# A change to a kernel

A Trainium2 kernel in raw Bass. Each change is traced through the code before it is run; then its result is given, and at the end why.

## The inputs

From the reference program:

~~~python
D_MODEL = 1024
BATCH = 1
SEQ = 512
DEPTH = 2
N_MIXERS = 2
N_HGRN_LAYERS = (DEPTH + 1) // 2
N_ATTN_LAYERS = DEPTH // 2
HGRN_EXPAND = 128
HGRN_HEADS = D_MODEL // HGRN_EXPAND
HGRN_KEY_DIM = HGRN_EXPAND
HGRN_VAL_DIM = D_MODEL // HGRN_HEADS
HGRN_QK_WIDTH = HGRN_HEADS * HGRN_KEY_DIM
HGRN_V_WIDTH = HGRN_HEADS * HGRN_VAL_DIM
HGRN_IN_WIDTH = 2 * HGRN_QK_WIDTH + 2 * HGRN_V_WIDTH
HGRN_CHUNK = 64
ATTN_HEAD_DIM = 128
DILATED_GROUPS = ((128, 1), (512, 4), (2048, 16))
HEADS_PER_GROUP = 4
N_GROUPS = len(DILATED_GROUPS)
ATTN_HEADS = HEADS_PER_GROUP * N_GROUPS
ATTN_WIDTH = ATTN_HEADS * ATTN_HEAD_DIM
ROPE_THETA = 10000.0
D_FF = ((8 * D_MODEL // 3 + 255) // 256) * 256
NORM_EPS = 1e-6
DEPTH_2 = 1
D_RNN = D_MODEL
RG_HEADS = 4
RG_BLOCK = D_RNN // RG_HEADS
RG_C = 8.0
CONV4_WIDTH = 4
D_CONV = D_MODEL
CONV3_WIDTH = 3
D_FF_2 = ((8 * D_MODEL + 3 * 256 - 1) // (3 * 256)) * 256
PLE_DIM = 256
EPS = 1e-6
W_IN = sum(IN_SPLITS)
_drawn_inputs = setup_inputs
def setup_inputs(seed=0):
    out = dict(first_inputs(seed))
    for name, value in second_inputs(seed + 1).items():
        if name != "x":
            out[name + "_2"] = value
    return out
def setup_inputs(seed=0):
    import zlib
    import numpy as np
    out = dict(_drawn_inputs(seed))
    spreads = {}
    factors = {'hgrn_out_norm': 3.08,
     'b_rg_r_2': 61.482,
     'b_rg_i_2': 32.893,
     'g_ple_2': 7.301,
     'norm_ffn': 3.586,
     'attn_w_qkv': 3.229,
     'attn_w_out': 3.226}
    for name, (base, spread) in spreads.items():
        noise = np.random.default_rng([zlib.crc32(name.encode()), seed]).standard_normal(out[name].shape)
        drawn = base * np.exp(spread * noise) if base else spread * noise
        out[name] = __import__('jax').numpy.asarray(drawn.astype(out[name].dtype))
    for name, factor in factors.items():
        out[name] = (out[name] * factor).astype(out[name].dtype)
    return out
~~~

## The kernel

This version passes the check below. Parts that the changes do not touch are left out, as marked.

~~~python
from contextlib import ExitStack
import numpy as np
import concourse.bass as bass
from concourse import mybir
F32 = mybir.dt.float32
F32R = mybir.dt.float32r
U8 = mybir.dt.uint8
ALU = mybir.AluOpType
ACT = mybir.ActivationFunctionType
AX_X = mybir.AxisListType.X
P = 128
S = 512
DM = 1024
KC = DM // P
DFF = 2816
FT = DFF // P
TT = S // P
# ... lines 18 to 49 left out
    return first
def group_plan():
    at, first = 0, {}
    for name, n in (("f", 4), ("q", 4), ("i", 4), ("g", 4), ("hgrn_out", 4),
                    ("up0", FT), ("down0", 4),
                    ("a0", 6), ("a1", 4), ("a2", 4), ("v1", 2), ("v2", 2), ("attn_out", 4),
                    ("up1", FT), ("down1", 4),
                    ("rx", 4), ("cx", 8), ("rg", 8), ("bg", 8), ("yg", 8), ("rg_out", 4),
                    ("up2", FT), ("down2", 4), ("ple", 4), ("gate", 4)):
        first[name] = at
        at += n
    return first
SQ0 = [KC * m for m in range(5)] + [KC * (m + 1) for m in range(5, 8)]
# ... lines 63 to 68 stand in the diff
STEPS = len(LEVELS) + 1
def mixer_order():
    f, q, i, g = PAN["f"], PAN["q"], PAN["i"], PAN["g"]
    order = [f, q, i, i + 1, i + 2, i + 3]
    for k in range(1, PAIRS):
        order += [f + k, q + k, g + k - 1]
    return order + [g + PAIRS - 1]
MIX = mixer_order()
HOUT = len(MIX)
def at_f(p):
    return 6 + 3 * (p - 1) if p else 0
def at_q(p):
    return at_f(p) + 1
def at_g(p):
    return 8 + 3 * p if p < PAIRS - 1 else HOUT - 1
class Chain:
    def __init__(self, eng, sem):
        self.eng, self.sem, self.base, self.k, self.i, self.per = eng, sem, 0, 0, None, 0
# ... lines 87 to 101 left out
        self.base += self.per * n
        self.k, self.i = 0, None
FIRST_CUTS = (0, 2, 4, KC)
FAC_LO = 32
def build(nc, wall, x_t, p_t, vecs_d, ident_d, cs_d, lmask_d, amask_d, sel_d, out_t):
    with ExitStack() as ctx:
        UNIT = 4 * S
        def sb(name, shape, dt=F32):
            return ctx.enter_context(nc.sbuf_tensor(name, shape, dt))
        def sem(name):
            return ctx.enter_context(nc.semaphore(name))
        h = sb("h", [P, KC, S])
        raw = sb("raw", [P, 2, PANEL])
# ... lines 115 to 121 stand in the diff
        ssq2 = sb("ssq2", [P, S])
# ... lines 123 to 129 stand in the diff
        lb = sb("lb", [P, 6, KC])
        spl = sb("spl", [P, 6, KC])
        lmask = sb("lmask", [P, len(LEVELS) + 1, P], U8)
        amask = sb("amask", [P, 4, P])
        region["sel"] = (nc.sbuf_base + 31) // 32 * 32
        sel = sb("sel", [P, GH, P])
        mst = sb("mst", [P, AH, TT])
        lst = sb("lst", [P, AH, TT])
        cols = sb("cols", [P, 8, TT])
        k_endt, state = (t[:, 0:3 * P].rearrange("p (c d) -> p c d", d=P) for t in (ssq, ssq2))
        sb("pad", [P, 16])
        region["u"] = (nc.sbuf_base + 31) // 32 * 32
        sb("region_u", [P, 2 * KC * S])
        region["a"] = (nc.sbuf_base + 31) // 32 * 32
        sb("region_a", [P, 2 * FT * S])
        def place(name, where, unit, shape, dt=F32):
            return nc.alloc_sbuf_tensor_at(name, shape, dt, offset=region[where] + int(unit * UNIT))
# ... lines 147 to 174 left out
        fac = place("fac", "a", 36, [P, 3, S], F32R)
        trow = place("trow", "a", 39, [GH, S])
        x4 = place("x4", "a", 0, [P, KC, S])
        x4_hi = place("x4_hi", "a", 8, [P, KC, S], F32R)
        x4_lo = place("x4_lo", "a", 16, [P, KC, S], F32R)
        rr = place("rr", "a", 24, [P, KC, S])
        cc = place("cc", "a", 32, [P, KC, S])
        m2 = place("m2", "a", 8, [P, KC, S])
        m_hi = place("m_hi", "a", 8, [P, KC, S], F32R)
        m_lo = place("m_lo", "a", 16, [P, KC, S], F32R)
        asq = place("asq", "a", 40, [P, 2, S])
        gel = place("gel", "a", 42, [P, 2, S])
# ... lines 187 to 192 stand in the diff
        MS = PB[4]
        def pair(g):
            return PB[2 * (g % 2)], PB[2 * (g % 2) + 1]
        def token_bank(n_th, t):
            return PB[6 + t] if n_th == 0 and t < 2 else PB[4 + t] if n_th == 2 and t >= 2 else PB[t]
        raw_loaded = [sem("raw_loaded0"), sem("raw_loaded1")]
        x_loaded = [sem(f"x_loaded{j}") for j in range(KC // 2)]
        vecs_loaded = sem("vecs_loaded")
        p_loaded = sem("p_loaded")
        const_loaded = sem("const_loaded")
        cs_loaded = sem("cs_loaded")
        out_stored = sem("out_stored")
        hi_ready = sem("hi_ready")
        lo_ready = sem("lo_ready")
        panel_done = sem("panel_done")
        group_free = sem("group_free")
        consts_ready = sem("consts_ready")
        waits_apart = sem("waits_apart")
        act_chain = sem("act_chain")
        dve_chain = sem("dve_chain")
        masks_ready = sem("masks_ready")
# ... lines 214 to 219 stand in the diff
        rstd_ready = sem("rstd_ready")
        gains_joined = sem("gains_joined")
        first_loaded = [sem(f"first_loaded{n}") for n in range(len(FIRST_CUTS) - 1)]
        x0_loaded = sem("x0_loaded")
        first_hi = sem("first_hi")
        first_lo = sem("first_lo")
        uhi_ready = sem("uhi_ready")
        u_ready = sem("u_ready")
        sgin_ready = sem("sgin_ready")
        sg_ready = sem("sg_ready")
        r4_ready = sem("r4_ready")
        t5_ready = sem("t5_ready")
# ... lines 232 to 241 left out
        bin_ready = sem("bin_ready")
        yin_ready = sem("yin_ready")
        act_ready = sem("act_ready")
        fsig_ready = sem("fsig_ready")
        lev_done = sem("lev_done")
        lev_free = sem("lev_free")
        qdec_ready = sem("qdec_ready")
        kend_ready = sem("kend_ready")
        decay_made = sem("decay_made")
        ket_done = sem("ket_done")
        ket_ready = sem("ket_ready")
        kv_done = sem("kv_done")
# ... lines 254 to 259 stand in the diff
        oh_ready = sem("oh_ready")
        rot_ready = sem("rot_ready")
        v_ready = sem("v_ready")
        qk_ready = sem("qk_ready")
        s_done = sem("s_done")
        max_ready = sem("max_ready")
        p_ready = sem("p_ready")
        pt_done = sem("pt_done")
        pt_ready = sem("pt_ready")
        pv_done = sem("pv_done")
        oraw_ready = sem("oraw_ready")
        mrows_done = sem("mrows_done")
        sums_ready = sem("sums_ready")
# ... lines 273 to 306 left out
        side_done = sem("side_done")
# ... lines 308 to 338 left out
        def level_bank(l):
            return PB[5 + l % 2]
# ... lines 341 to 344 left out
        def tail_bank(hd):
            return PB[5] if hd == HG - 1 else PB[7]
        def root_bank(hd):
            return PB[6] if hd == HG - 1 else MS
        def key_bank(hd):
            return PB[hd - 1] if hd >= HG - 2 else tail_bank(hd)
# ... lines 351 to 358 left out
        def score_bank(hd):
            return PB[5] if hd < GH else PB[5 + hd % 2]
        def turn_bank(hd):
            return PB[7] if hd < GH or hd % 2 == 0 else MS
        def weigh_bank(hd):
            return PB[7] if hd < GH else PB[(4, 5, 6, 7, 2, 3, 2, 3)[hd - GH]]
        def factor_bank(hd):
            return PB[(5, 6, 7, 4)[hd % 4]]
# ... lines 367 to 370 left out
        def row_bank(g):
            t = PB[5 + g][0:GH, :]
# ... lines 373 to 375 left out
        def lrow(g):
            return ssq[0:GH, :] if g == 2 else sq[0:GH, g, :]
# ... lines 378 to 381 left out
        def rg_banks(q):
            return [PB[n] for n in ((4, 5), (6, 7), (0, 1), (2, 3))[q]]
        def tokens(t):
            return slice(t * S // 2, (t + 1) * S // 2)
        def part_bank(t, c):
            return PB[5 + c] if t else pair(GRP["gate"] + 3)[c]
        def sum_bank(t):
            return PB[7] if t else MS
        def ple_banks(q):
            return (PB[5], PB[6]) if q == 2 else pair(GRP["ple"] + q)
        def rx_banks(t):
            return [PB[n] for n in ((0, 1), (2, 3), (6, 7), (4, 5))[t]]
        block = ctx.enter_context(nc.Block())
        @block.sync
        def _(sp):
# ... lines 397 to 434 left out
            sp.dma_start(un[:], p_t.rearrange("(k p) s -> p k s", p=P)).then_inc(p_loaded, 16)
# ... lines 436 to 450 left out
        def _(pool):
            def lo(p, s, i=None):
                q = p if i is None else i * 2 + p
                pool.wait_ge(hi_ready, q + 1)
                for k in range(PANEL // S):
                    c = slice(k * S, (k + 1) * S)
                    ins = nc.gpsimd.tensor_tensor(w_lo[:, s, c], raw[:, s, c], w_hi[:, s, c].bitcast(F32),
                                                  ALU.subtract)
# ... lines 459 to 466 left out
            def lo_piece(p, a, b):
# ... lines 468 to 470 left out
                for k in range(a, b):
                    c = slice(k * S, (k + 1) * S)
                    ins = nc.gpsimd.tensor_tensor(w_lo[:, s, c], raw[:, s, c], w_hi[:, s, c].bitcast(F32), ALU.subtract)
# ... lines 474 to 490 left out
            nc.gpsimd.memset(ones[:], 1.0).then_inc(consts_ready, 1)
            nc.gpsimd.memset(sel[:], 0.0).then_inc(consts_ready, 1)
            for k in range(4):
# ... lines 494 to 496 left out
                nc.gpsimd.tensor_tensor(w_lo[:, 0, c], raw[:, 0, c], w_hi[:, 0, c].bitcast(F32), ALU.subtract)\
# ... lines 498 to 500 left out
            pool.wait_ge(sum_added, 6)
# ... lines 502 to 507 left out
            for p in range(PAIRS):
# ... lines 509 to 513 left out
                if p < PAIRS - 1:
# ... lines 515 to 535 left out
        def _(act):
            ch = Chain(act, act_chain)
            def af(out, in_, func, **k):
                return nc.scalar.activation(out, in_, func, **k)
            def conv(p, i=None, step=2):
# ... lines 541 to 548 left out
                af(w_hi[:, s, :], raw[:, s, :], ACT.Copy).then_inc(hi_ready, 1)
            def squares(m, j):
# ... lines 551 to 553 left out
                for a in range(2 if m == TWIN else 1):
                    n = SQ0[m] + (2 * j + a if m == TWIN else j)
                    if n >= 2:
                        act.wait_ge(sum_added, n - 1)
                    k = {"scale": vec(GAIN[m], j)} if a else {}
                    af(sq[:, n % 2, :], h[:, j, :], ACT.Square, **k).then_inc(sq_ready, 1)
            def gain_of(m, j):
                return vec(GAIN[m] + (KC if m == TWIN else 0), j)
            def upper(m, j):
                if m == 0:
                    if j:
                        act.wait_ge(x_loaded[j // 2], 16)
                else:
                    act.wait_ge(h_ready, KC * (m - 1 if m <= TWIN else m) + j + 1)
# ... lines 568 to 573 stand in the diff
                    ch.link(af(rstd2[:], MS[:], ACT.Ln, bias=eps[:, 0:1], scale=1.0 / DM))
                    af(rstd2[:], rstd2[:], ACT.Exp, scale=-0.5).then_inc(r4_ready, 1)
                    act.wait_ge(t5_ready, 1)
                    ch.link(af(rstd[:], sq[:, 0, :], ACT.Ln, bias=eps[:, 0:1], scale=1.0 / DM))
                    af(rstd[:], rstd[:], ACT.Exp, scale=-0.5).then_inc(r5_ready, 1)
                    return
                ch.step(af(rstd[:], MS[:], ACT.Ln, bias=eps[:, 0:1], scale=1.0 / DM))
                if m == 0:
                    ch.step(af(rcol[:, 0:TT], PB[5][:, 0:TT], ACT.Ln, bias=eps[:, 0:1], scale=1.0 / DM))
                ch.settle()
                af(rstd[:], rstd[:], ACT.Exp, scale=-0.5).then_inc(rstd_ready, 1)
                if m == 0:
                    ch.link(af(rcol[:, 0:TT], rcol[:, 0:TT], ACT.Exp, scale=-0.5))
            def column_scale():
                act.wait_ge(columns_done, 1)
                for n, bank in enumerate((PB[5], MS)):
                    af(rcol[:, n * TT:(n + 1) * TT], bank[:].rearrange("p (k c) -> p k c", c=P)[:, :, 0], ACT.Copy)\
                        .then_inc(columns_scaled, 1)
                act.wait_ge(columns_scaled, 2)
            def residual(p0, per, m, ahead=False):
                for q in range(4):
                    for t in range(per - 1):
                        conv(p0 + per * q + t + 2)
                    if ahead and q < 2:
                        conv(p0 + per * (q + 1) + 1)
                    for j in (2 * q, 2 * q + 1):
                        upper(m, j)
                    if not (ahead and q < 2):
# ... lines 602 to 607 stand in the diff
                    if s == 0:
                        norm_scale(m)
                    act.wait_ge(sgin_ready, FT * f + s + 1)
                    af(sq[:, s, :], sq[:, s, :], ACT.Silu).then_inc(sg_ready, 1)
                with act.Fori(0, FT // 2 - 1) as i:
                    for s in range(2):
                        conv(PAN[f"up{f}"] + s + 4, i)
                        act.wait_ge(sgin_ready, i * 2 + (FT * f + s + 3))
                        af(sq[:, s, :], sq[:, s, :], ACT.Silu).then_inc(sg_ready, 1)
                residual(PAN[f"down{f}"], 3, m + 1)
            act.wait_ge(consts_ready, 1)
            ch.link(af(eps[:], ones[:, 0:1], ACT.Copy, scale=EPS))
            def first_upper(n):
                a, b = FIRST_CUTS[n], FIRST_CUTS[n + 1]
                act.wait_ge(first_loaded[n], 16)
                af(w_hi[:, 0, a * HALF:b * HALF], raw[:, 0, a * HALF:b * HALF], ACT.Copy).then_inc(first_hi, 1)
# ... lines 624 to 653 left out
            def by_tokens(p0, g, n_th, col, tile):
                conv(p0 + 2)
                for t in range(TT):
# ... lines 657 to 660 left out
                    ins = af(tile(t), token_bank(n_th, t)[:], ACT.Copy, scale=rcol[:, col + t:col + t + 1])
                    if t % 2:
                        ins.then_inc(group_free, 1)
                conv(p0 + 3)
            for t in range(2):
                by_tokens(2 + 2 * t, 2 + 2 * t, t, 0, lambda c: val[:, c, t * S:(t + 1) * S])
            def keys_by_token(hd):
                act.wait_ge(ket_done, hd + 1)
                if hd:
                    act.wait_ge(kv_done, hd if hd < HG - 1 else hd - 1)
                af(keys_turned(hd), key_bank(hd)[:, 0:3 * P].rearrange("p (c d) -> p c d", d=P), ACT.Copy)\
                    .then_inc(ket_ready, 1)
            def head_squares(hd):
                act.wait_ge(o_done, hd + 1)
# ... lines 675 to 680 stand in the diff
                    act.wait_ge(on_ready, hd)
                ch.step(af(root_of(hd)[:], root_bank(hd)[:], ACT.Ln, bias=eps[:, 0:1], scale=1.0 / P))
            def root_exp(hd):
                ch.settle()
                af(root_of(hd)[:], root_of(hd)[:], ACT.Exp, scale=-0.5).then_inc(orstd_ready, 1)
            def root(hd):
                root_log(hd)
                root_exp(hd)
            def tail(hd, step):
                if step == 0:
                    keys_by_token(hd)
                elif step == 2:
# ... lines 693 to 695 left out
            for p in range(PAIRS):
                if p:
                    conv(7 + 3 * p)
                for l in range(STEPS):
                    if p:
                        tail(2 * p - 2 + l // 4, l % 4)
                        if l == (1 if p < PAIRS - 1 else 2):
                            gates(p - 1)
                    if p < PAIRS - 1 and l == 2:
                        conv(8 + 3 * p)
                        sigmoids(p + 1)
                    if p < PAIRS - 1 and l == 5:
# ... lines 708 to 713 left out
            gates(PAIRS - 1)
# ... lines 715 to 732 left out
            def turned(hd):
                act.wait_ge(pt_done, hd + 1)
                if hd < GH:
                    af(pt_b[:, 1:TT, :], MS[:, P:S].rearrange("p (n c) -> p n c", c=P), ACT.Copy)
                af(turned_scores(hd), turn_bank(hd)[:].rearrange("p (n c) -> p n c", c=P), ACT.Copy)\
                    .then_inc(pt_ready, 1)
            def halves(g, t):
                for c in range(2):
                    bank = pair(GRP[f"a{g}"] + t)[c]
                    act.wait_ge(qk_ready, 4 * g + t)
                    af(rot[0:64, c, :], bank[64:128, :], ACT.Copy)
                    af(rot[64:128, c, :], bank[0:64, :], ACT.Copy).then_inc(rot_ready, 1)
            def values(g, c):
# ... lines 746 to 752 left out
                ins = af(av[:, g, c, :], token_bank(2 + g, c)[:], ACT.Copy, scale=rcol[:, k:k + 1])
# ... lines 754 to 758 left out
            def attended(hd):
                act.wait_ge(pv_done, hd + 1)
                af(by_four(o_raw[:, hd, :]), weigh_bank(hd)[:].rearrange("p (r a) -> p r a", r=TT), ACT.Copy)\
                    .then_inc(oraw_ready, 1)
            def weighted_upper(hd):
                act.wait_ge(prod_ready, hd + 1)
                af(ao_hi[:, hd, :], factor_bank(hd)[:], ACT.Copy).then_inc(aohi_ready, 1)
# ... lines 766 to 809 left out
            for g in range(3):
                act.wait_ge(fac_made, g + 1)
                af(fac[0:GH, g, :], erow[:, g, :], ACT.Copy).then_inc(fac_upper, 1)
# ... lines 813 to 829 left out
            norm_scale(TWIN)
            for t in range(4):
# ... lines 832 to 838 left out
                for j in (2 * t, 2 * t + 1):
                    act.wait_ge(x4_made, j + 1)
                    af(x4_hi[:, j, :], x4[:, j, :], ACT.Copy).then_inc(x4_upper, 1)
# ... lines 842 to 845 left out
            for s in range(2):
                for q in range(4):
# ... lines 848 to 851 left out
                    for c in range(2):
# ... lines 853 to 855 left out
                        else:
                            if j >= 2:
                                act.wait_ge(xi_ready, j - 1)
                            af(un[:, c, :], rg_banks(q)[c][:], ACT.Sigmoid, bias=vec(V_BI, j)).then_inc(ig_ready, 1)
# ... lines 860 to 871 left out
            for j in range(KC):
# ... lines 873 to 875 left out
                af(sq[:, s, :], rr[:, j, :], ACT.Tanh, scale=spl[:, 0, j:j + 1]).then_inc(decay_ready, 1)
# ... lines 877 to 880 left out
                af(un[:, s, :], un[:, s, :], ACT.Tanh, scale=0.5).then_inc(sgc_ready, 1)
# ... lines 882 to 886 left out
            for j in range(KC):
# ... lines 888 to 891 left out
                af(sq[:, s, :], sq[:, s, :], ACT.Gelu_apprx_tanh).then_inc(gel_ready, 1)
                af(un[:, s, :], un[:, s, :], ACT.Tanh, scale=0.5).then_inc(gel_ready, 1)
# ... lines 894 to 896 left out
                af(m_hi[:, j, :], un[:, s, :], ACT.Copy, scale=0.5).then_inc(mhi_ready, 1)
            residual(PAN["rg_out"], 1, 5)
            ffn(2, 5)
            for q in range(4):
# ... lines 901 to 904 left out
                for c in range(2):
                    ins = af(side[:, 2 * q + c, :], ple_banks(q)[c][:], ACT.Copy)
# ... lines 907 to 956 left out
        def _(dve):
# ... lines 958 to 960 left out
            def lower(m, j):
                dve.wait_ge(uhi_ready, KC * m + j + 1)
                stt(u_lo[:, j, :], h[:, j, :], vec(GAIN[m] + (KC if m == TWIN else 0), j), u_hi[:, j, :].bitcast(F32),
                    ALU.mult, ALU.subtract).then_inc(u_ready, 1)
            def sums(m, j):
                for a in range(2 if m == TWIN else 1):
                    n = SQ0[m] + (2 * j + a if m == TWIN else j)
                    total = ssq2 if a else ssq
                    dve.wait_ge(sq_ready, n + 1)
                    if j == 0:
                        ins = cp(total[:], sq[:, n % 2, :])
                    else:
                        dve.wait_ge(sum_added, n)
                        ins = tt(total[:], total[:], sq[:, n % 2, :], ALU.add)
                    ins.then_inc(sum_added, 1)
            def residual(p0, g0, per, r, m):
                for q in range(4):
                    dve.wait_ge(panel_done, p0 + per * (q + 1))
                    for c in range(2):
                        j = 2 * q + c
                        tt(h[:, j, :], h[:, j, :], pair(g0 + q)[c][:], ALU.add).then_inc(h_ready, 1)
                    dve.wait_ge(h_ready, KC * r + 2 * q + 2)
                    dve.sem_inc(group_free, 1)
                    for c in range(2):
# ... lines 985 to 990 stand in the diff
                dve.wait_ge(ready, before + 2)
                dve.sem_inc(group_free, 1)
            def ffn(f, r, m):
                dve.wait_ge(rstd_ready, m + 1)
                with dve.Fori(0, FT // 2) as i:
                    ch.enter(i, 4)
                    for s in range(2):
                        g = GRP[f"up{f}"] + s
                        dve.wait_ge(panel_done, i * 2 + (PAN[f"up{f}"] + s + 1))
                        tt(sq[:, s, :], pair(g)[0][:], rstd[:], ALU.mult).then_inc(sgin_ready, 1)
                        tt(un[:, s, :], pair(g)[1][:], rstd[:], ALU.mult).then_inc(group_free, 1)
                        dve.wait_ge(group_free, i * 2 + (g + 3))
                        dve.wait_ge(sg_ready, i * 2 + (FT * f + s + 1))
                        ch.link(tt(un[:, s, :], un[:, s, :], sq[:, s, :], ALU.mult))
                        ch.link(cp(act_hi[:, i * 2 + s, :], un[:, s, :]))
                        tt(act_lo[:, i * 2 + s, :], un[:, s, :], act_hi[:, i * 2 + s, :].bitcast(F32),
                           ALU.subtract).then_inc(act_ready, 1)
                ch.leave(FT // 2)
                if f == 2:
                    dve.wait_ge(p_loaded, 16)
                    ch.link(cp(p_hi[:], un[:]))
                    tt(p_lo[:], un[:], p_hi[:].bitcast(F32), ALU.subtract).then_inc(pf_ready, 1)
# ... lines 1013 to 1020 left out
            for k in range(3):
                ins = tt(lb[:, k, :], row[k], lb[:, 3, :], ALU.subtract)
# ... lines 1023 to 1028 left out
            twin = vecs[:, GAIN[TWIN] + KC:GAIN[TWIN] + 2 * KC]
            tt(twin, vecs[:, GAIN[TWIN]:GAIN[TWIN] + KC], twin, ALU.mult).then_inc(gains_joined, 1)
# ... lines 1031 to 1081 left out
            def take_products(p, a):
                n = 2 * STEPS * p + a
                dve.wait_ge(lev_done, n + 1)
                bank = PB[5 + a][:].rearrange("p (n c) -> p n c", c=P)
                s3 = scores[(2 * p + a) % 4][:].rearrange("p (n c) -> p n c", c=P)
                tt(s3, bank, ident[:].rearrange("p (n c) -> p n c", n=1).to_broadcast([P, TT, P]), ALU.mult)\
                    .then_inc(lev_free, 1)
            def take_level(p, l):
# ... lines 1090 to 1092 left out
                bank = level_bank(l)[:].rearrange("p (a n c) -> p a n c", a=2 * TT, c=span_of(l))
                nc.vector.copy_predicated(later_half(scores_of_pair[p % 2][:], l), level_mask(l), bank)\
                    .then_inc(lev_free, 2)
            def chunk_states(hd):
                bank, to = tail_bank(hd), states_of(hd)
                ends = decay_at(hd // 2, STEPS)[:, (hd % 2) * TT:(hd % 2 + 1) * TT]
                dve.wait_ge(kv_done, hd + 1)
                dve.wait_ge(decay_made, (STEPS - 1) * (hd // 2 + 1))
                if hd:
                    dve.wait_ge(o_done, hd if hd < HG - 1 else hd - 1)
                ch.link(cp(to[:, 0, :], bank[:, 0:P]))
                for c in range(1, 3):
                    ins = stt(to[:, c, :], to[:, c - 1, :], ends[:, c:c + 1], bank[:, c * P:(c + 1) * P],
                              ALU.mult, ALU.add)
                    if c == 1:
                        ch.link(ins)
                ins.then_inc(states_ready, 1)
            def head_scaled(hd):
# ... lines 1111 to 1116 stand in the diff
                out = root_bank(hd)[:]
                ch.link(tt(out, out, gate[:, hd % 4, :], ALU.mult))
                ch.link(cp(o_hi[:, hd, :], out))
                tt(o_lo[:, hd, :], out, o_hi[:, hd, :].bitcast(F32), ALU.subtract).then_inc(oh_ready, 1)
            def tail(hd, step):
                if step == 1:
                    chunk_states(hd)
                elif step == 3:
                    head_scaled(hd)
            forget_in(0)
            query_in(0)
            forgets(0)
            keys(0)
# ... lines 1130 to 1138 left out
                ch.link(ts(spl[:, 3, :], spl[:, 3, :], 1.0 / k, None, ALU.add))
            ch.link(tt(spl[:, 3, :], spl[:, 3, :], spl[:, 1, :], ALU.mult))
            ch.link(stt(spl[:, 0, :], spl[:, 3, :], 2.0, spl[:, 0, :], ALU.mult, ALU.add))
            ch.link(ts(spl[:, 0, :], spl[:, 0, :], RG_C, None, ALU.mult))
            ts(spl[:, 4, :], spl[:, 0, :], -1.0, None, ALU.mult)
            ts(spl[:, 5, :], spl[:, 0, :], -2.0, None, ALU.mult)
            dve.wait_ge(const_loaded, 80)
            cp(lmask[:], lmask_f[:]).then_inc(masks_ready, 1)
            cp(sel_r[:], sel[:]).then_inc(sel_ready, 1)
            dve.wait_ge(masks_ready, 1)
            for p in range(PAIRS):
                for l in range(STEPS):
                    if l == 0:
# ... lines 1152 to 1157 stand in the diff
                        gate_in(p - 1)
                    if l == 4 and p:
                        head_gated(2 * p - 2)
                    if l == 0 and p > 1:
                        head_gated(2 * p - 3)
                    if p < PAIRS - 1:
                        if l == 2:
                            forget_in(p + 1)
                        elif l == 3:
                            forgets(p + 1)
                        elif l == 5:
                            keys(p + 1)
# ... lines 1170 to 1177 left out
            gate_in(PAIRS - 1)
# ... lines 1179 to 1183 left out
            def rotate(g, t):
                grp = GRP[f"a{g}"] + t
                for c in range(2):
                    j = (t // 2) * AH + GH * g + 2 * (t % 2) + c
                    dve.wait_ge(rot_ready, 2 * (4 * g + t) + c + 1)
                    bank = pair(grp)[c][:]
                    ch.step(tt(bank, bank, cs[:, 0, :], ALU.mult))
                    ch.link(tt(rot[:, c, :], rot[:, c, :], cs[:, 1, :], ALU.mult))
                    if g:
                        ins = tt(by_residue(aqk[:, j, :]), in_order(bank), in_order(rot[:, c, :]), ALU.add)
                    else:
                        ins = tt(aqk[:, j, :], bank, rot[:, c, :], ALU.add)
# ... lines 1196 to 1200 left out
            def maxima(hd):
# ... lines 1202 to 1204 left out
                bank = score_bank(hd)[:].rearrange("p (n c) -> p n c", c=P)
                ch.step(tt(s_h[:], bank, spread(0 if hd < 2 * GH else 2), ALU.add))
                if hd < GH:
                    prev = PB[6][:, P:S].rearrange("p (n c) -> p n c", c=P)
# ... lines 1209 to 1249 left out
            ch.link(cp(trow[:], PB[5][0:GH, :]))
            for g in (1, 2):
                ch.link(tt(in_order(trow[:]), in_order(trow[:]), row_bank(g), ALU.max))
            for g in range(3):
                ins = tt(in_order(erow[:, g, :]), row_bank(g), in_order(trow[:]), ALU.subtract)
# ... lines 1255 to 1269 left out
            for g in range(3):
                dve.wait_ge(fac_upper, g + 1)
                tt(fac[FAC_LO:FAC_LO + GH, g, :], erow[:, g, :], fac[0:GH, g, :].bitcast(F32), ALU.subtract)\
                    .then_inc(fac_ready, 1)
            def weighted(hd):
                dve.wait_ge(fac_done, hd + 1)
                dve.wait_ge(oraw_ready, hd + 1)
                bank = factor_bank(hd)[:]
                tt(bank, o_raw[:, hd, :], bank, ALU.mult).then_inc(prod_ready, 1)
            for first in (0, 6):
                weighted(first)
                for hd in range(first, first + 6):
# ... lines 1282 to 1284 left out
                    tt(ao_lo[:, hd, :], factor_bank(hd)[:], ao_hi[:, hd, :].bitcast(F32), ALU.subtract)\
# ... lines 1286 to 1289 left out
            ch.link(tt(sq[:, 0, :], rstd2[:], rstd2[:], ALU.mult))
            tt(sq[:, 0, :], sq[:, 0, :], PB[5][:], ALU.mult).then_inc(t5_ready, 1)
# ... lines 1292 to 1317 left out
            def x4_lower(t):
                for j in (2 * t, 2 * t + 1):
                    dve.wait_ge(x4_upper, j + 1)
                    tt(x4_lo[:, j, :], x4[:, j, :], x4_hi[:, j, :].bitcast(F32), ALU.subtract).then_inc(x4_ready, 1)
# ... lines 1322 to 1326 left out
            ch.link(tt(ssq2[:], rstd[:], rstd[:], ALU.mult))
            x4_lower(3)
            for j in range(KC):
# ... lines 1330 to 1332 left out
                ch.step(tt(sq[:, s, :], pair(g)[1][:], ssq2[:], ALU.mult))
                stt(h[:, j, :], h[:, j, :], vec(GAIN[TWIN], j), rstd2[:], ALU.mult, ALU.mult).then_inc(h_ready, 1)
                ch.settle()
                ch.link(tt(b[:], b[:], sq[:, s, :], ALU.mult))
# ... lines 1337 to 1340 left out
            for j in range(KC):
                dve.wait_ge(ig_ready, j + 1)
                tt(x4[:, j, :], x4[:, j, :], un[:, j % 2, :], ALU.mult).then_inc(xi_ready, 1)
# ... lines 1344 to 1350 left out
            for j in range(KC):
                s, g = j % 2, GRP["bg"] + j
                dve.wait_ge(decay_ready, 3 * j + 3)
                stt(m2[:, j, :], asq[:, s, :], 1.0, sq[:, s, :], ALU.add, ALU.mult).then_inc(m2_ready, 1)
                dve.wait_ge(panel_done, PAN["bg"] + j + 1)
                tt(un[:, s, :], pair(g)[1][:], rstd[:], ALU.mult).then_inc(bin_ready, 1)
# ... lines 1357 to 1362 left out
                ch.step(stt(cc[:, j, :], un[:, s, :], 1.0, cc[:, j, :], ALU.add, ALU.mult))
            for j in range(KC):
                s, g = j % 2, GRP["yg"] + j
                dve.wait_ge(panel_done, PAN["yg"] + j + 1)
                tt(sq[:, s, :], pair(g)[0][:], rstd[:], ALU.mult).then_inc(yin_ready, 1)
                tt(un[:, s, :], pair(g)[1][:], rstd[:], ALU.mult).then_inc(yin_ready, 1)
# ... lines 1369 to 1373 left out
                ch.link(stt(un[:, s, :], un[:, s, :], 1.0, sq[:, s, :], ALU.add, ALU.mult))
                ch.link(tt(un[:, s, :], un[:, s, :], rr[:, j, :], ALU.mult))
                tt(un[:, s, :], un[:, s, :], cc[:, j, :], ALU.add).then_inc(merged_ready, 1)
                dve.wait_ge(mhi_ready, j + 1)
                stt(m_lo[:, j, :], un[:, s, :], 0.5, m_hi[:, j, :].bitcast(F32), ALU.mult, ALU.subtract)\
# ... lines 1379 to 1387 left out
            def last_gain(j, n, cut):
                dve.wait_ge(sq_ready, SQ0[7] + n + 1)
                ts(h[:, j, cut], h[:, j, cut], vec(GAIN[7], j), None, ALU.mult).then_inc(gained, 1)
            dve.wait_ge(rstd_ready, 7)
            for q in range(3):
# ... lines 1393 to 1402 left out
                for j in (2 * q, 2 * q + 1):
                    dve.wait_ge(sq_ready, SQ0[7] + j + 1)
                    if j == 0:
                        ins = cp(ssq[:], sq8[:, j, :])
                    else:
                        dve.wait_ge(sum_added, SQ0[7] + j)
                        ins = tt(ssq[:], ssq[:], sq8[:, j, :], ALU.add)
                    ins.then_inc(sum_added, 1)
# ... lines 1411 to 1440 left out
        def _(pe):
            def mm(out, lhsT, rhs, start=True, stop=True):
                return nc.tensor.matmul(out, lhsT, rhs, start=start, stop=stop, skip_group_check=True)
            def at(c, i, step):
                return c if i is None else i * step + c
            def panel(p, g, x_hi, x_lo, i=None, pstep=2, gstep=2, ks=tuple(range(KC)), first=True, last=True,
# ... lines 1447 to 1455 left out
                for n, k in enumerate(ks):
# ... lines 1457 to 1462 left out
                    for c in range(2):
                        mm(banks[c][:], w[0][:, n, c * P:(c + 1) * P], x_hi[:, k, :], first and n == 0, False)
                        mm(banks[c][:], w[0][:, n, c * P:(c + 1) * P], x_lo[:, k, :], False, False)
# ... lines 1466 to 1470 left out
                for c in range(2):
                    for n, k in enumerate(ks):
                        ins = mm(banks[c][:], w[1][:, n, c * P:(c + 1) * P], x_hi[:, k, :], False,
                                 last and n == nk - 1)
                if late:
                    pe.wait_ge(inputs[0], inputs[1] + last_k + 1)
                    for c in range(2):
                        for a, (v, x) in enumerate(((w[0], x_hi), (w[0], x_lo), (w[1], x_hi))):
                            ins = mm(banks[c][:], v[:, nk - 1, c * P:(c + 1) * P], x[:, last_k, :], False, a == 2)
                ins.then_inc(panel_done, 1)
            def first_panel():
                w = [t[:, 0, :].rearrange("p (k c) -> p k c", c=HALF) for t in (w_hi, w_lo)]
                pe.wait_ge(group_free, 1)
                for k in range(KC):
# ... lines 1485 to 1489 left out
                    for c in range(2):
                        for a, (v, x) in enumerate(((w[0], u_hi), (w[0], u_lo), (w[1], u_hi))):
                            ins = mm(pair(0)[c][:], v[:, k, c * P:(c + 1) * P], x[:, k, :], k == 0 and a == 0,
# ... lines 1493 to 1515 left out
            def by_tokens(p0, g, n_th, tile_of, beside=None):
                for s in range(2):
# ... lines 1518 to 1520 left out
                    pe.wait_ge(lo_ready, p + 1)
                    for t in range(TT):
                        if s == 0 and t % 2 == 0 and (n_th or t) and (n_th, t) != (2, 2):
                            pe.wait_ge(group_free, g + t // 2 + 1)
                        for n in range(4):
                            k = 4 * s + n
                            for a, (x, v) in enumerate(((u_hi, w[0]), (u_lo, w[0]), (u_hi, w[1]))):
                                ins = mm(token_bank(n_th, t)[:], tile_of(x[:, k, :], t), v[:, n, :], k == 0 and a == 0,
                                         k == KC - 1 and a == 2)
                        if t == TT - 1:
                            ins.then_inc(panel_done, 1)
                        elif s:
                            ins.then_inc(tok_done, 1)
# ... lines 1534 to 1544 stand in the diff
            def token_columns():
                pe.wait_ge(rstd_ready, 3)
                for k in range(2 * TT):
                    bank, tile_of = ((PB[5], near), (MS, far))[k // TT]
                    ins = nc.tensor.transpose(near(bank, k % TT), tile_of(rstd, k % TT), ident[:])
                ins.then_inc(columns_done, 1)
            def last_sum(t):
                pe.wait_ge(sum_added, SQ0[7] + 6)
                mm(sum_bank(t)[:, tokens(t)], ones[:], ssq[:, tokens(t)], True, False)
                for c in range(2):
                    pe.wait_ge(sq_ready, SQ0[7] + 6 + 2 * t + c + 1)
                    ins = mm(sum_bank(t)[:, tokens(t)], ones[:], sq8[:, 6 + c, tokens(t)], False, c == 1)
                ins.then_inc(ms_ready, 1)
            def last_gates(p, g):
                w = [t[:, p % 2, :].rearrange("p (k c) -> p k c", c=HALF) for t in (w_hi, w_lo)]
                def part(t, c, k, v, x, first, last):
                    return mm(part_bank(t, c)[:, tokens(t)], v[:, k, c * P:(c + 1) * P], x[:, k, tokens(t)], first, last)
# ... lines 1562 to 1589 left out
            for _ in range(17):
                ins = mm(PB[7][:, 0:P], ones[:], ones[:])
# ... lines 1592 to 1595 left out
            def k_step(n, k, x_hi, x_lo):
# ... lines 1597 to 1600 left out
                for c in range(2):
                    for a, (v, x) in enumerate(((w[0], x_hi), (w[0], x_lo), (w[1], x_hi))):
                        ins = mm(pair(n)[c][:], v[:, k, c * P:(c + 1) * P], x[:, k, :], k == 0 and a == 0,
# ... lines 1604 to 1609 left out
            def level(p, l, a):
# ... lines 1611 to 1624 left out
                for c in range(TT * a, TT * a + TT):
                    if l == 0:
                        ins = mm(near(PB[5 + a], c - TT * a), near(key[p % 2], c), near(q, c))
                    else:
                        ins = mm(level_bank(l)[:, c * P // 2:(c + 1) * P // 2], near(key[p % 2], c),
                                 halves_of(near(q, c), l)[1])
                ins.then_inc(lev_done, 1)
            def keys_by_token(hd):
                pe.wait_ge(kend_ready, (STEPS - 1) * (hd // 2 + 1))
                if hd >= HG - 2:
                    pe.wait_ge(lev_free, 2 * STEPS * PAIRS - 2 * (HG - 1 - hd))
# ... lines 1636 to 1640 left out
            def chunk_states(hd):
                pe.wait_ge(ket_ready, hd + 1)
                if hd == HG - 2:
                    pe.wait_ge(on_ready, hd)
                for c in range(TT - 1):
                    ins = mm(near(tail_bank(hd), c), keys_turned(hd)[:, c, :], near(val[:, c, :], hd))
                ins.then_inc(kv_done, 1)
            def outputs(hd):
                pe.wait_ge(states_ready, hd + 1)
                pe.wait_ge(qdec_ready, STEPS * (hd // 2 + 1))
                pe.wait_ge(lev_free, 2 * STEPS * (hd // 2 + 1))
                bank = tail_bank(hd)
                for c in range(TT):
                    ins = mm(near(bank, c), near(val[:, c, :], hd), near(scores[hd % 4], c), True, c == 0)
                    if c:
                        ins = mm(near(bank, c), states_of(hd)[:, c - 1, :], near(q_dec[hd // 2 % 2], TT * (hd % 2) + c),
# ... lines 1657 to 1666 stand in the diff
                elif step == 1:
                    chunk_states(hd)
                elif step == 2:
                    outputs(hd)
                else:
                    mean_squares(hd)
            pe.wait_ge(const_loaded, 80)
            for p in range(PAIRS):
                for l in range(STEPS):
                    level(p, l, 0)
                    level(p, l, 1)
                    if p:
                        tail(2 * p - 2 + l // 4, l % 4)
                    if p < PAIRS - 1:
# ... lines 1681 to 1706 left out
            def score(hd):
# ... lines 1708 to 1713 left out
                for n in range(TT):
                    ins = mm(near(score_bank(hd), n), near(q, n), near(k, n))
                    if hd < GH and n:
                        ins = mm(near(PB[6], n), near(q, n), near(k, n - 1))
                ins.then_inc(s_done, 1)
            def turn(hd):
# ... lines 1720 to 1724 left out
                for n in range(TT):
                    ins = nc.tensor.transpose(near(turn_bank(hd), n), scores_of(hd)[:, n, :], ident[:])
                    if hd < GH and n:
                        ins = nc.tensor.transpose(near(MS, n), s_ab[1][:, n, :], ident[:])
                ins.then_inc(pt_done, 1)
            def weigh(hd):
                g, c = hd // GH, (hd % GH) * P
                bank = weigh_bank(hd)
                pe.wait_ge(v_ready, g + 1)
                pe.wait_ge(pt_ready, hd + 1)
                for n in range(TT):
                    ins = mm(near(bank, n), av[:, g, n, c:c + P], turned_scores(hd)[:, n, :], True, g > 0 or n == 0)
                    if g == 0 and n:
                        ins = mm(near(bank, n), av[:, g, n - 1, c:c + P], pt_b[:, n, :], False, True)
                ins.then_inc(pv_done, 1)
            def rows(src, done):
                for g in range(3):
                    for n in range(TT):
                        ins = nc.tensor.transpose(PB[5 + g][0:GH, n * P:(n + 1) * P],
                                                  src[:, GH * g:GH * (g + 1), n], ident[:])
                ins.then_inc(done, 1)
            def factor(hd):
# ... lines 1747 to 1751 left out
                mm(factor_bank(hd)[:], sel_r[:, hd % GH, :], fac[:, hd // GH, :]).then_inc(fac_done, 1)
# ... lines 1753 to 1833 left out
            for t in range(4):
                if t == 3:
                    pe.wait_ge(t5_ready, 1)
                panel(PAN["rx"] + t, GRP["rx"] + min(t, 1), u_hi, u_lo, banks=rx_banks(t), m=TWIN if t == 1 else None,
                      inputs=None if t else (u_ready, KC * TWIN))
            project("cx", KC, u_hi, u_lo)
            for s in range(2):
# ... lines 1841 to 1843 left out
                for q in range(4):
# ... lines 1845 to 1847 left out
                    for c in range(2):
                        for n in range(2):
                            k = 2 * q + n
                            for a, (v, x) in enumerate(((w[0], x4_hi), (w[0], x4_lo), (w[1], x4_hi))):
                                ins = mm(rg_banks(q)[c][:], v[:, k, c * P:(c + 1) * P], x[:, k, :],
# ... lines 1853 to 1862 left out
            for q in range(4):
                if q != 2:
                    pe.wait_ge(group_free, GRP["ple"] + q + 1)
                for c in range(2):
                    j = 2 * q + c
                    for k in range(2):
                        for a, (v, x) in enumerate(((w[0], p_hi), (w[0], p_lo), (w[1], p_hi))):
                            ins = mm(ple_banks(q)[c][:], v[:, k, j * P:(j + 1) * P], x[:, k, :],
# ... lines 1871 to 1878 left out
            for _ in range(9):
                mm(part_bank(0, 0)[:, 0:P], ones[:], ones[:])
# ... lines 1881 to 1926 left out
def _constants():
# ... lines 1928 to 1935 left out
    amask = np.stack([np.where(m, 0.0, MASKED) for m in am] + [lm[0].astype(np.float64)], axis=1)
# ... lines 1937 to 1939 left out
    return np.eye(P, dtype=np.float32), cs.astype(np.float32), lmask, amask.astype(np.float32), sel
# ... lines 1941 to 1957 left out
~~~

## The check

Each version is built for the chip and then run in the instruction-level simulator with its race detector on. The run must end, and the outputs must be finite and agree with the reference within bounds. A version can fail by a data race, a semaphore race, a deadlock, NaN or inf, wrong values, a read of memory that it has not written, or a refusal by the build. The simulator fills memory that was never written with NaN and refuses most reads of bytes that still belong to an earlier tile. The race detector takes semaphore waits and drains, with what follows from them, as order. Queue order serves between TensorE's matmuls and transposes, except in the row-tile case below; on another engine it does not order a compute instruction's write after an earlier compute instruction's read, whatever the distance. It also counts as data races, when nothing orders them, two engines on one PSUM bank and 32-partition quadrant, reads included; two matmuls from different row tiles of one tiling mode into one bank and quadrant; and two Pool instructions in which different Q7 cores both read or both write the same 16 partitions, the cores being counted from each operand's start partition. A wait on an engine's compute instruction covers its earlier compute instructions. Most reads of SBUF or PSUM bytes last written under another tensor's name are refused, padding included.

## Change 1, to the kernel above

~~~diff
--- before.py
+++ after.py
@@ -63,6 +63,9 @@
 GAIN = [V_NORM + KC * m for m in range(5)] + [V_NORM + KC * (m + 1) for m in range(5, 8)]
 TWIN = 4
 OUT_SPLIT = 6
+SPLIT_HEADS = 4
+def splits_before(m):
+    return m - 1 + (m > TWIN)
 PAN = panel_plan()
 GRP = group_plan()
 PAIRS = HG // 2
@@ -115,7 +118,7 @@
         w_hi = sb("w_hi", [P, 2, PANEL], F32R)
         w_lo = sb("w_lo", [P, 2, PANEL], F32R)
         sq = sb("sq", [P, 2, S])
-        region = {"un": (nc.sbuf_base + 31) // 32 * 32}
+        region = {"un": (nc.sbuf_base + 31) // 32 * 32, "sq": (nc.sbuf_base + 31) // 32 * 32 - 2 * UNIT}
         un = sb("un", [P, 2, S])
         ssq = sb("ssq", [P, S])
         region["ssq2"] = (nc.sbuf_base + 31) // 32 * 32
@@ -123,7 +126,8 @@
         rstd2 = sb("rstd2", [P, S])
         rstd = sb("rstd", [P, S])
         rcol = sb("rcol", [P, 2 * TT])
-        ones = sb("ones", [P, P])
+        ones_r = sb("ones_r", [P, P], F32R)
+        ones = ones_r[:].bitcast(F32)
         ident = sb("ident", [P, P])
         vecs = sb("vecs", [P, V_ALL])
         eps = sb("eps", [P, 1])
@@ -187,6 +191,8 @@
         side = place("side", "a", 0, [P, KC, S])
         sgate = place("sgate", "a", 8, [P, KC, S])
         sq8 = place("sq8", "a", 16, [P, KC, S])
+        sum_hi = [place(f"sum_hi{a}", where, 0, [P, S], F32R) for a, where in enumerate(("sq", "un"))]
+        sum_lo = [place(f"sum_lo{a}", where, 1, [P, S], F32R) for a, where in enumerate(("sq", "un"))]
         p_hi = place("p_hi", "ssq2", 0, [P, 2, S], F32R)
         p_lo = place("p_lo", "un", 0, [P, 2, S], F32R)
         PB = [ctx.enter_context(nc.psum_tensor(f"bank{i}", [P, S], F32)) for i in range(8)]
@@ -214,6 +220,8 @@
         h_ready = sem("h_ready")
         sq_ready = sem("sq_ready")
         sum_added = sem("sum_added")
+        sum_upper = sem("sum_upper")
+        sum_split = sem("sum_split")
         ms_ready = sem("ms_ready")
         columns_done = sem("columns_done")
         columns_scaled = sem("columns_scaled")
@@ -254,6 +262,8 @@
         states_ready = sem("states_ready")
         o_done = sem("o_done")
         osq_ready = sem("osq_ready")
+        osq_upper = sem("osq_upper")
+        osq_split = sem("osq_split")
         oms_done = sem("oms_done")
         orstd_ready = sem("orstd_ready")
         on_ready = sem("on_ready")
@@ -568,6 +578,10 @@
                 if m == TWIN and j == 0:
                     act.wait_ge(gains_joined, 1)
                 af(u_hi[:, j, :], h[:, j, :], ACT.Copy, scale=gain_of(m, j)).then_inc(uhi_ready, 1)
+            def upper_sums(m):
+                for a in range(2 if m == TWIN else 1):
+                    act.wait_ge(sum_added, SQ0[m] + (2 * KC - 1 + a if m == TWIN else KC))
+                    af(sum_hi[a][:], (ssq2 if a else ssq)[:], ACT.Copy).then_inc(sum_upper, 1)
             def norm_scale(m):
                 act.wait_ge(ms_ready, m + 1)
                 if m == TWIN:
@@ -602,6 +616,8 @@
                         conv(p0 + per * (q + 1) + 1)
                     for j in (2 * q, 2 * q + 1):
                         squares(m, j)
+                if m < 6:
+                    upper_sums(m)
             def ffn(f, m):
                 for s in range(2):
                     conv(PAN[f"up{f}"] + s + 2)
@@ -675,6 +691,11 @@
                 if hd > 1:
                     act.wait_ge(oms_done, hd - 1)
                 af(sq[:, hd % 2, :], tail_bank(hd)[:], ACT.Square).then_inc(osq_ready, 1)
+                if hd < SPLIT_HEADS:
+                    act.wait_ge(osq_ready, hd + 1)
+                    if hd:
+                        act.wait_ge(oms_done, hd)
+                    af(sum_hi[1][:], sq[:, hd % 2, :], ACT.Copy).then_inc(osq_upper, 1)
             def root_log(hd):
                 act.wait_ge(oms_done, hd + 1)
                 if 0 < hd < HG - 1:
@@ -985,6 +1006,12 @@
                         lower(m, 2 * q + c)
                     for c in range(2):
                         sums(m, 2 * q + c)
+                for a in range(0 if m == 6 else 2 if m == TWIN else 1):
+                    dve.wait_ge(sum_upper, splits_before(m) + a + 1)
+                    if m == TWIN:
+                        dve.wait_ge(sum_added, SQ0[m] + 2 * KC)
+                    tt(sum_lo[a][:], (ssq2 if a else ssq)[:], sum_hi[a][:].bitcast(F32), ALU.subtract)\
+                        .then_inc(sum_split, 1)
             def scaled_pair(g, tiles, ready, before):
                 for c in range(2):
                     tt(tiles[c], pair(g)[c][:], rstd[:], ALU.mult).then_inc(ready, 1)
@@ -1111,6 +1138,9 @@
                 dve.wait_ge(orstd_ready, hd + 1)
                 stt(root_bank(hd)[:], tail_bank(hd)[:], vec(V_HG, 0), root_of(hd)[:], ALU.mult, ALU.mult)\
                     .then_inc(on_ready, 1)
+            def head_lower(hd):
+                dve.wait_ge(osq_upper, hd + 1)
+                tt(sum_lo[1][:], sq[:, hd % 2, :], sum_hi[1][:].bitcast(F32), ALU.subtract).then_inc(osq_split, 1)
             def head_gated(hd):
                 dve.wait_ge(on_ready, hd + 1)
                 dve.wait_ge(gate_ready, hd // 2 + 1)
@@ -1152,6 +1182,8 @@
                         take_products(p, 0)
                         take_products(p, 1)
                     else:
+                        if 0 < p < PAIRS - 1 and l % 4 == 3:
+                            head_lower(2 * p - 2 + l // 4)
                         fold_queries(p, l)
                         take_level(p, l)
                     if p and l == (1 if p < PAIRS - 1 else 2):
@@ -1534,11 +1566,14 @@
                         if beside:
                             beside(s, t)
             def norm(m):
-                pe.wait_ge(sum_added, SQ0[m] + (2 * KC if m == TWIN else KC))
-                ins = mm(MS[:], ones[:], ssq[:])
-                if m == TWIN:
-                    ins = mm(PB[5][:], ones[:], ssq2[:])
-                if m == 0:
+                if 0 < m < 6:
+                    for a, bank in enumerate((MS, PB[5]) if m == TWIN else (MS,)):
+                        pe.wait_ge(sum_split, splits_before(m) + a + 1)
+                        mm(bank[:], ones_r[:], sum_hi[a][:], True, False)
+                        ins = mm(bank[:], ones_r[:], sum_lo[a][:], False, True)
+                else:
+                    pe.wait_ge(sum_added, SQ0[m] + KC)
+                    ins = mm(MS[:], ones[:], ssq[:])
                     for t in range(TT):
                         ins = mm(PB[5][:, t:t + 1], near(ssq, t), ones[:, 0:1])
                 ins.then_inc(ms_ready, 1)
@@ -1657,10 +1692,15 @@
                                  False, True)
                 ins.then_inc(o_done, 1)
             def mean_squares(hd):
-                pe.wait_ge(osq_ready, hd + 1)
                 if 0 < hd < HG - 1:
                     pe.wait_ge(oh_ready, hd)
-                mm(root_bank(hd)[:], ones[:], sq[:, hd % 2, :]).then_inc(oms_done, 1)
+                if hd < SPLIT_HEADS:
+                    pe.wait_ge(osq_split, hd + 1)
+                    mm(root_bank(hd)[:], ones_r[:], sum_hi[1][:], True, False)
+                    mm(root_bank(hd)[:], ones_r[:], sum_lo[1][:], False, True).then_inc(oms_done, 1)
+                else:
+                    pe.wait_ge(osq_ready, hd + 1)
+                    mm(root_bank(hd)[:], ones[:], sq[:, hd % 2, :]).then_inc(oms_done, 1)
             def tail(hd, step):
                 if step == 0:
                     keys_by_token(hd)
~~~

### Trace

1. Hunks, in order.
   - `SPLIT_HEADS = 4` and `splits_before(m)` are added.
   - `region["sq"]` is the aligned base after `sq`, minus `2 * UNIT`.
   - `ones` becomes an F32 view of a new F32R tensor `ones_r`.
   - `sum_hi[0]`/`sum_lo[0]` lie on the two halves of `sq`, and `sum_hi[1]`/`sum_lo[1]` on the halves of `un`.
   - Semaphores `sum_upper`, `sum_split`, `osq_upper`, `osq_split` are new.
   - ACT gets `upper_sums(m)`, called at the end of `residual` for m < 6, and a copy in `head_squares` for heads 0 to 3.
   - DVE gets a subtract loop after `residual` and `head_lower`, called at l = 3 and 7.
   - PE `norm` and `mean_squares` use hi and lo matmuls.

2. Addresses. UNIT is 4*512 = 2048 bytes and `sq` is 2*512*4 = 4096 bytes per partition, so subtracting 2*UNIT from its aligned end gives its start. Units 0 and 1 are `sq[:, 0, :]` and `sq[:, 1, :]`; `un` splits the same way. No pool grows: `ones_r` replaces `ones` at the same size.

3. Is `ones` still usable? `ones_r[:].bitcast(F32)` is an access pattern, and the old uses `ones[:]`, `ones[:, 0:1]` only slice it. The memset writes F32 1.0 under tensor `ones_r`, and the matmul reads the same tensor as F32R. The value 1.0 is exact. Other F32R operands (`w_hi`, `sel_r`) are written as F32R, while this F32R matmul operand is written through an F32 view. The Trainium skill does not say that this is refused; it remains a small risk of a build refusal.

4. Counts. SQ0 = 0, 8, 16, 24, 32, 48, 56, 64. `splits_before` gives 0, 1, 2, 3, 5 for m = 1 to 5. `sum_upper` is then awaited at 1, 2, 3, then 4 and 5 for TWIN, then 6, matching ACT's one increment per a. `sum_split` follows the same numbers. For TWIN, `ssq` is last added at n = 32+14, the 15th count, and `ssq2` at the 16th: ACT waits 47 and 48.

5. Does ACT overwrite `sq[:, 0, :]` too early? For ordinary m it waits for all 8 sums, so every DVE read of `sq` is over. For TWIN at 47, n = 46 (slot 0) has been read, and n = 47 sits in slot 1. `sum_lo[0]` overwrites slot 1, and DVE first waits `sum_added` at 48. For ordinary m the `sum_upper` wait carries the same order transitively. `un[:, 0, :]` was last read by DVE in `ffn(1)`; the `sum_added` wait covers those earlier DVE instructions. No gap.

6. Who reuses `sq` and `un` after the norm? PE increments `ms_ready` on the last matmul. ACT's `norm_scale` waits for it, and the DVE ffn waits `rstd_ready`. For TWIN, ACT has waited `ms_ready` before `r4_ready`, and `sq[:, 0, :]` is rewritten for `t5_ready`; the `r4_ready` wait itself is in a left-out line. Reuse rewrites bytes under `sq` before reading them in the ffn.

7. Can the ends of `residual` deadlock? ACT issues all eight squares (sixteen for TWIN) and its `conv` calls first, then waits for sums that need only those squares. DVE waits on `sum_upper` after its last sum. PE's `norm` waits `sum_split` after that. No arrow points back.

8. Heads. At head 0 ACT squares into `sq[:, 0, :]`, waits its own `osq_ready` 1, copies to `sum_hi[1]`, and raises `osq_upper` to 1. DVE subtracts, and PE waits `osq_split` 1. At head 2 the square waits `oms_done` 1 and the copy waits `oms_done` 2, so PE has finished reading head 1's hi and lo. DVE's new write of `sum_lo[1]` inherits that through `osq_upper`. At head 4 the square waits `oms_done` 3, past head 2's use of slot 0. Heads 4 to 7 wait `osq_ready` at 5 to 8, still one increment per head.

9. Is `head_lower` called for every split head? p = 1 gives heads 0 (l = 3) and 1 (l = 7); p = 2 gives heads 2 and 3. It precedes `take_level` at l = 3, and waits for ACT's step 2, which waits for PE `outputs` at l = 2. That waits for `states_ready` from DVE's l = 1 step. The level 3 folding after `head_lower` is needed only from PE's level 4 on, after `outputs`. PE `mean_squares` at l = 3 comes last, and `head_scaled` follows it on DVE. No cycle.

10. Does anything else use `un` while heads 0 to 3 run? The HGRN input helpers and the remaining placements are left out. The printed uses of `un` lie in the ffns, the recurrence and the final part; no printed line conflicts.

11. `norm`'s else branch. Its column matmuls into `PB[5][:, t:t + 1]` were under `if m == 0` and now also run for m = 6. The final phase waits `rstd_ready` 7 and `last_sum` serves SQ0[7], so a norm for m = 6 exists. Can these writes strike `ple_banks(2)`, which is PB[5] and PB[6]?

12. ACT copies `ple_banks(2)` to `side`. If PE's norm ran between the ple matmuls and that copy, four columns would be lost, with a bank conflict. The call of `norm(6)` is left out. Group numbering places gate after ple, and each gate group g waits `group_free` at g + 1, which releases group g - 2. For the first gate group that is ple q = 2, whose release follows ACT's copy if the left-out increment matches the count. A norm inside a gate panel, as rx carries `m=TWIN`, then comes after the read. If it came before the ple matmuls instead, their `start` would overwrite the columns.

13. The next use of PB[5] is `part_bank(1, 0)` in the last gate, on PE, with its own first flag. The extra reads of `ssq` precede the `ms_ready` increment, so DVE's `cp(ssq[:], sq8...)` after `rstd_ready` 7 is ordered. On the printed evidence the extra columns are wasted work.

14. Values. hi plus lo recovers the fp32 sum closely, and both matmuls accumulate in one bank with start on the first only. MS and PB[5] receive the same quantities as before. PE order serves between the two.

15. Weighing: the riskiest new accesses are the m = 6 columns in PB[5], closed only by the inferred `group_free` order, and `sum_hi[1]`/`sum_lo[1]` in `un` during the mixer, closed by `act.wait_ge(oms_done, hd)` as far as is printed. A race ranks first among remaining risks, then a build refusal over `ones_r`. The forecast is a pass.

Verdict before the run: it passes the check (chance of passing: 73 in 100).

### Result

The version failed with a data race.

~~~text
PsumBankConflict: PSUM bank conflict (core 0): Activation READ(bank5) and the earlier PE WRITE(bank5) both use PSUM bank 5, partitions 0-31, and nothing orders them: the earlier instruction is PE instruction #9178 and engine Activation is only synchronized with PE instructions through #9162.
Prior Instruction I-9718 :  PE Matmult out=[dt.float32@bank5_set+2:[[512, 128], [1, 1]]] in=[dt.float32@ones_r_set:[[128, 128], [1, 1]], dt.float32@ssq_set+256:[[512, 128], [1, 128]]] start_tensor_calc=True stop_tensor_calc=True tile_size=(128, 128) tile_position=(0, 0) 
Current Instruction I-1881 : ACT Activation wait:S[side_done]>=3 out=[dt.float32@side_93_set+2048:[[4096, 128], [1, 512]]] in=[dt.float32@bank5_set:[[512, 128], [1, 512]], 0, 1, 0] func=ActivationFunctionType.Copy 
~~~

## Trying a fix

Step 12 describes this conflict, then dismisses it. Activation's read of `bank5` into `side`+2048 is q = 2, c = 0, waiting `side_done` at 3. PE #9178 is the t = 2 column matmul (`bank5`+2, `ssq`+256) of `norm(6)`; Activation is ordered only through #9162. The lost `if m == 0:` must return.

~~~diff
--- before.py
+++ after.py
@@ -1575,6 +1575,7 @@
                     pe.wait_ge(sum_added, SQ0[m] + KC)
                     ins = mm(MS[:], ones[:], ssq[:])
-                    for t in range(TT):
-                        ins = mm(PB[5][:, t:t + 1], near(ssq, t), ones[:, 0:1])
+                    if m == 0:
+                        for t in range(TT):
+                            ins = mm(PB[5][:, t:t + 1], near(ssq, t), ones[:, 0:1])
                 ins.then_inc(ms_ready, 1)
             def token_columns():
~~~

With the guard back, `norm(6)` writes only `MS`, as in the passing kernel, and its `ms_ready` increment sits on that matmul. `norm(0)` keeps its four columns, and the split branch for m from 1 to 5 is untouched. No count or space changes. What remains is a second fault in the final phase or in the values of the split sums, which the stop at this conflict could have hidden; the final phase is otherwise unchanged, so a pass is likely. Chance of passing: 90 in 100.

The patched version passed the check.

The patched version passed the simulator check, which confirms the cause; it was not run on a chip. The patch cures the fault: norm 6 writes only `MS` and no ordering is added. It gives up nothing of the change, since the split sums of norms 1 to 5 and of heads 0 to 3 stay. That the write came from `norm(6)` rests on a call in left-out lines, and the pass supports it.

## Why change 1 failed

The rule is in the message and on the PSUM page of the Trainium skill: accesses of two engines to one bank and quadrant must be ordered. Before the change, `if m == 0:` kept norm 6 out of PB[5], so no wait was needed there. A run on a chip could go wrong too: for two accesses that meet, that page reports an error status and wrong data, and a column matmul that lands before the copy also replaces ple values.

The trace in hindsight. Steps 11 and 12 found the place, then step 12 dismissed it with "A norm inside a gate panel, as rx carries `m=TWIN`, then comes after the read". That assumed both where norm 6 is called and that a `group_free` wait covers PB[5]. The message refutes the order.

The printed code already spoke against leaning on it. `if q != 2:` before `pe.wait_ge(group_free, GRP["ple"] + q + 1)` shows that this group stands outside the pair rotation, and `pair(g)` names only PB[0] to PB[3]. The new branch waits `sum_added` alone. ACT issues the squares behind that count in `ffn(2, 5)`, ahead of its copies to `side`, so the count can be complete before PB[5] is read. A guard dropped from a write into a bank with another live use should have been ranked as the likely fault.

Step 13 then called the columns "wasted work", and step 15 let the inferred order close them. The doubt in step 3 about `ones_r` did not come true: the patched version was built and passed.

To carry over. When a rewrite of branches folds a guarded PSUM write into an `else`, list every value that now reaches it, and for each find what orders the write with the bank's other users at that time: a wait where the other user is on another engine.
